# A change to a kernel

A Trainium2 kernel in Tile. Each change is traced through the code before it is run; then its result is given, and at the end why.

## The inputs

From the reference program:

~~~python
D_MODEL = 1024
BATCH = 1
SEQ = 256
DEPTH = 1
DEC_BATCH = 1
DEC_SEQ = 1024
PAST_LEN = 128
HEAD_DIM = 64
A_HEADS = 8
A_KV_HEADS = 2
A_WINDOW = 128
B_GROUPS = ((128, 1), (512, 4), (2048, 16))
B_HEADS_PER_GROUP = 4
B_HEADS = B_HEADS_PER_GROUP * len(B_GROUPS)
N_BIAS_HEADS = A_HEADS + B_HEADS
REL_BUCKETS = 32
REL_MAX_DISTANCE = 1024
D_FF = 4 * D_MODEL
A_Q = A_HEADS * HEAD_DIM
A_KV = A_KV_HEADS * HEAD_DIM
B_W = B_HEADS * HEAD_DIM
B_OUT = B_HEADS_PER_GROUP * HEAD_DIM
IN_COLS = A_Q + 2 * A_KV + 3 * B_W + 2 * D_MODEL
RMS_EPS = 1e-6
NEG_INF = -1e30
kernel_name = 'hybrid_gated_window_dilated_encoder'
_drawn_inputs = setup_inputs
def setup_inputs(seed: int = 0) -> dict:
    key = jax.random.key(seed)
    ks = jax.random.split(key, 14)
    def nrm(k, shape, scale):
        return scale * jax.random.normal(k, shape, jnp.float32)
    return {
        'x_prompt': nrm(ks[0], (BATCH, SEQ, D_MODEL), 1.0),
        'x_sample': nrm(ks[1], (DEC_BATCH, DEC_SEQ, D_MODEL), 1.0),
        'rel_bias': nrm(ks[2], (REL_BUCKETS, N_BIAS_HEADS), 0.5),
        'g_mix': 1.0 + nrm(ks[3], (DEPTH, D_MODEL), 0.05),
        'w_in': nrm(ks[4], (DEPTH, D_MODEL, IN_COLS), D_MODEL ** -0.5),
        'b_gate': nrm(ks[5], (DEPTH, 2 * D_MODEL), 0.1),
        'w_branch_a': nrm(ks[6], (DEPTH, A_Q, D_MODEL), A_Q ** -0.5),
        'w_branch_b': nrm(ks[7], (DEPTH, B_OUT, D_MODEL), B_OUT ** -0.5),
        'w_out': nrm(ks[8], (DEPTH, D_MODEL, D_MODEL), D_MODEL ** -0.5),
        'attn_sink': nrm(ks[9], (DEPTH, A_HEADS), 0.5),
        'g_mlp': 1.0 + nrm(ks[10], (DEPTH, D_MODEL), 0.05),
        'w_up': nrm(ks[11], (DEPTH, D_MODEL, D_FF), D_MODEL ** -0.5),
        'w_down': nrm(ks[12], (DEPTH, D_FF, D_MODEL), D_FF ** -0.5),
        'g_final': 1.0 + nrm(ks[13], (D_MODEL,), 0.05),
    }
def setup_inputs(seed=0):
    import zlib
    import numpy as np
    out = dict(_drawn_inputs(seed))
    spreads = {}
    factors = {'g_mix': 6.058, 'b_gate': 8.0, 'attn_sink': 8.0, 'g_mlp': 4.64}
    for name, (base, spread) in spreads.items():
        noise = np.random.default_rng([zlib.crc32(name.encode()), seed]).standard_normal(out[name].shape)
        drawn = base * np.exp(spread * noise) if base else spread * noise
        out[name] = __import__('jax').numpy.asarray(drawn.astype(out[name].dtype))
    for name, factor in factors.items():
        out[name] = (out[name] * factor).astype(out[name].dtype)
    return out
~~~

## The kernel

This version passes the check below. Parts that the changes do not touch are left out, as marked.

~~~python
from contextlib import ExitStack
import numpy as np
import concourse.bass as bass
import concourse.tile as tile
from concourse import mybir
from concourse._compat import with_exitstack
from concourse.masks import make_identity
F32 = mybir.dt.float32
F32R = mybir.dt.float32r
AF = mybir.ActivationFunctionType
ALU = mybir.AluOpType
P = 128
D = 1024
KC = D // P
# ... lines 15 to 21 left out
FF = 4 * D
# ... lines 23 to 27 left out
N_M, N_Q, N_W = 33, 8, 10
AHEAD = 1
TH = T // 2
A11, A12, S2, S3, S1, A22, S4 = range(7)
LINES = ((1, 128, 1, 0, AH, 512, 255), (1, 64, 1, AH, BH, 384, 191), (4, 64, 1, AH + BH, BH, 384, 191),
# ... lines 33 to 38 left out
HALVES = (slice(0, HD), slice(HD, P))
# ... lines 40 to 46 left out
    for step, window, same, _, _, length, zero in LINES:
# ... lines 48 to 56 left out
    tiles = []
# ... lines 58 to 78 left out
):
# ... lines 80 to 89 left out
    w_up3 = w_up[0].rearrange("(k p) n -> p k n", p=P)
# ... lines 91 to 93 left out
    small = ctx.enter_context(tc.tile_pool(name="small", bufs=4))
    slots = ctx.enter_context(tc.tile_pool(name="slots", bufs=N_M))
    psum = ctx.enter_context(tc.tile_pool(name="psum", bufs=1, space=PSUM))
    narrow, narrows = ExitStack(), []
    def slot(name, shape=(P, D), dt=F32):
        return slots.tile(list(shape), dt, name=name, tag="m", bufs=N_M)
    def wslot(name, shape=(P, D), dt=F32):
        return slots.tile(list(shape), dt, name=name, tag="w", bufs=N_W)
    def qslot(name, shape, dt=F32):
        return narrows[0].tile(list(shape), dt, name=name, tag="q", bufs=N_Q)
    def bank(tag, name=None):
        return psum.tile([P, 512], F32, name=name or tag, tag=tag, bufs={"mm": 3, "sc": 2, "pt": 2, "pv": 1}[tag])
# ... lines 106 to 130 left out
        def at(self, k, t0, n, nk=1):
# ... lines 132 to 138 left out
    def split(hi, lo, src):
        nc.scalar.activation(hi, src, AF.Copy)
        nc.vector.tensor_tensor(lo, src, hi.bitcast(F32), op=ALU.subtract)
# ... lines 142 to 147 left out
    def run(gen):
        for _ in gen:
            pass
    specs, ready = [], []
    def spec_cols(src, c):
        specs.append((src[:, :, c : c + P], (P, KC, P), wslot))
    for c in PLAIN:
        spec_cols(w_in3, OFF_G + P * c)
    for c in range(0, KC, 4):
        specs.append((w_b3[:, :, P * c : P * c + 4 * P], (P, 2, 4 * P), wslot))
    for c in range(0, KC, 2):
        specs.append((w_a3[:, :, P * c : P * c + 2 * P], (P, 4, 2 * P), wslot))
    n_out = len(specs)
    for h in range(2):
        for i in range(4):
            specs.append((w_out3[:, 2 * i : 2 * i + 2, 512 * h : 512 * h + 512], (P, 2, 512), wslot))
    specs[n_out + 2] = specs[n_out + 2][:2] + (slot,)
    taken, raws = [0], []
    def fetch():
        src, shape, _ = specs[len(raws)]
        raws.append(wslot("raw", shape))
        nc.sync.dma_start(raws[-1], src)
    def prepare(shared=False):
# ... lines 171 to 173 left out
        _, shape, make = specs[i]
        hi, lo = make("whi", shape, F32R), make("wlo", shape, F32R)
        nc.scalar.activation(hi, raws[i], AF.Copy)
        h = shape[1] // 2 if shared else shape[1]
        for eng, k in ((nc.vector, slice(0, h)), (nc.gpsimd, slice(h, shape[1]))):
            if k.start < k.stop:
                eng.tensor_tensor(lo[:, k], raws[i][:, k], hi[:, k].bitcast(F32), op=ALU.subtract)
        ready.append((hi, lo))
# ... lines 182 to 191 left out
    bg = const.tile([P, 2 * KC], F32, name="bg")
# ... lines 193 to 197 left out
    def copy(out, in_, scale=None):
        flip[0] ^= 1
        if flip[0]:
            nc.scalar.activation(out, in_, AF.Copy, scale=1.0 if scale is None else scale)
# ... lines 202 to 206 left out
    scr_b = [dram.tile([T, 2, ROW], F32, name=f"scr_b{g}_") for g in range(3)]
# ... lines 208 to 215 left out
    def line(i, make):
        h0, n, length, _ = LINES[i][3:]
        first = sum(x[5] for x in LINES[:i])
        hs = make("raw", n=2)[: BUCKETS + 1, :length]
# ... lines 220 to 222 left out
        ps = bank("mm", "line")
        nc.tensor.matmul(ps[:NH, :length], tab, hs, start=True, stop=True)
        ln = make("raw", n=2)[:NH, :length]
# ... lines 226 to 230 left out
        lines.append(wide)
        yield
    act = [[None, None] for _ in range(7)]
    hp, xn = {}, {}
    def split_steps(hi, lo, src):
        nc.scalar.activation(hi, src, AF.Copy)
        yield
        nc.vector.tensor_tensor(lo, src, hi.bitcast(F32), op=ALU.subtract)
        yield
    def halves(which, raw):
        for i in range(2):
            act[which][i] = slot("chi", (P, 2, 512), F32R), slot("clo", (P, 2, 512), F32R)
            yield from split_steps(*act[which][i], raw[i])
    def steps_of(gen, n):
        for _ in range(n):
            next(gen, None)
# ... lines 247 to 249 left out
    def turned(t, tags=("pt", "pt")):
        banks = []
        for h in range(2):
            ps = bank(tags[h], "tr")
            for i in range(4):
                k = 4 * h + i
                nc.tensor.transpose(ps[:, P * i : P * (i + 1)], xn[t][:, P * k : P * (k + 1)], ident)
            banks.append(ps.rearrange("p (i q) -> p i q", i=4))
        del xn[t]
        return banks
    def six(ps, lefts, rights, first, last, mid=None):
        seq = [x for (lh, ll), (rh, rl) in zip(lefts, rights) for x in ((rl, lh), (rh, ll), (rh, lh))]
        for i, (a, b) in enumerate(seq):
            nc.tensor.matmul(ps, a, b, start=first and i == 0, stop=last and i == len(seq) - 1,
# ... lines 264 to 266 left out
    def each(part, sub):
        hi, lo = part
        if sub is None:
            return [(hi[:, k, :], lo[:, k, :]) for k in range(KC)]
        if len(hi.shape) == 4:
            return [(hi[:, sub, k, :], lo[:, sub, k, :]) for k in range(4)]
        return [(hi[:, 4 * sub + k, :], lo[:, 4 * sub + k, :]) for k in range(4)]
    def seven(ps, which, right, sub, first=True, last=True, mid=None):
        six(ps, [left(which, k) for k in range(4)], each(right, sub), first, last, mid)
    def prompt(part, tag="pv", mid=None):
        ps = bank(tag)
        lefts = [(hp[k // 4][0][:, k % 4, :], hp[k // 4][1][:, k % 4, :]) for k in range(KC)]
        six(ps[:, :NP], lefts, each(part, None), True, True, mid)
        return ps
    def right_pair(cols, out, make=wslot):
        raw = [make("raw", (P, KC, P)) for _ in range(2)]
        for i in range(2):
            nc.sync.dma_start(raw[i], cols[i])
        yield
        b11, b21, b12, b22 = raw[0][:, :4], raw[0][:, 4:], raw[1][:, :4], raw[1][:, 4:]
        ta, tb = make("ta", (P, 2, 4, P)), make("tb", (P, 2, 4, P))
        nc.gpsimd.tensor_tensor(tb[:, 0], b12, b11, op=ALU.subtract)
        nc.gpsimd.tensor_tensor(ta[:, 1], b22, b12, op=ALU.subtract)
        nc.gpsimd.tensor_tensor(ta[:, 0], b22, tb[:, 0], op=ALU.subtract)
        nc.gpsimd.tensor_tensor(tb[:, 1], b21, ta[:, 0], op=ALU.subtract)
        yield
        for src, shape in ((raw[0], (P, KC, P)), (ta, (P, 2, 4, P)), (tb, (P, 2, 4, P)), (raw[1], (P, KC, P))):
            out.append((wslot("whi", shape, F32R), wslot("wlo", shape, F32R)))
            yield from split_steps(*out[-1], src)
    def then(*gens):
        for g in gens:
            yield from g
# ... lines 299 to 303 left out
    scr_g = [dram.tile([P, T], F32, name=f"scr_g{c}") for c in range(2 * KC)]
    scr_h = [dram.tile([P, 2, 2, 512], F32, name=f"scr_h{i}") for i in range(2)]
    shared = {}
    def load_unit(u):
# ... lines 308 to 311 left out
        if u % 2 == 0:
            kk = [slot("kk", (P, NS), F32R) for _ in range(2)]
# ... lines 314 to 318 left out
        st["q"] = [Pair(slot("q", (P, NS), F32R), None) for _ in range(2)]
# ... lines 320 to 362 left out
    def attention_b(make):
        order = [(g, i, t, tile) for i in range(2) for g in (2, 1, 0) for t, tile in enumerate(_group_tiles(g))]
        n = len(order)
        held, live, bias = {}, {}, {}
        def load(j):
            if j >= n:
                return
            g, i, t, (pieces, W, _) = order[j]
# ... lines 371 to 376 left out
        def load_v(j):
            if j >= n:
                return
            g, i, t, (pieces, W, _) = order[j]
            v = held[j][1] = make("v", (P, 2, P), n=4)
            for a, (_, _, _, ka) in enumerate(pieces):
                for k in range(W // P):
                    nc.sync.dma_start(v[:, a + k, :], values_rows(g, i, ka // P + k))
        def scores(j):
            g, i, t, (pieces, W, c0) = order[j]
            qk, _ = held[j]
# ... lines 388 to 392 left out
            for h in range(2):
                ps = bank("sc")
                rows = HALVES[h]
                for a, (p0, nq, _, _) in enumerate(pieces):
                    nc.tensor.matmul(ps[p0 : p0 + nq, :W], qk[rows, p0 : p0 + nq],
                                     qk[rows, P + P * a : P + P * a + W], start=True, stop=True)
                nc.vector.tensor_tensor_reduce(s[:, h, :W], ps[:, :W], b[:, h, :], 1.0, -3.0e38,
                                               op0=ALU.add, op1=ALU.max, accum_out=m[:, h : h + 1])
# ... lines 401 to 406 left out
        def transposes(j):
            W = order[j][3][1]
            s, o = live[j]
            pt = make("pt", (P, 4, P), n=2)
            ps = bank("pt")
# ... lines 412 to 415 left out
            copy(pt[:, :a, :], ps[:, : P * a].rearrange("p (i q) -> p i q", q=P))
            live[j] = pt, o
        def values_of(j):
            g, i, t, (pieces, W, _) = order[j]
            (pt, o), (_, v) = live.pop(j), held.pop(j)
            pv = bank("pv")
            for h in range(2):
                for a, (p0, nq, _, _) in enumerate(pieces):
                    for k in range(W // P):
                        nc.tensor.matmul(pv[p0 : p0 + nq, HD * h : HD * h + HD], pt[:, 2 * k + h, p0 : p0 + nq],
                                         v[:, a + k, HALVES[h]], start=k == 0, stop=k == W // P - 1)
            copy(o[:, : 2 * HD], pv[:, : 2 * HD])
            for p0, nq, qa, _ in pieces:
# ... lines 429 to 446 left out
    def entering():
# ... lines 448 to 451 left out
        unit0 = load_unit(0), load_bias(0, wslot)
# ... lines 453 to 463 left out
    def home(t, k):
        return (act[A11], act[A12], h21, act[A22])[2 * (t // 4) + k // 4][k % 4 // 2]
# ... lines 466 to 471 left out
    with ExitStack() as pre:
        late = pre.enter_context(tc.tile_pool(name="values", bufs=1))
        def own(name, shape, dt=F32, n=1):
            return late.tile(list(shape), dt, name=name, tag=name, bufs=n)
        xs, sds = {}, {}
        gm = slot("gm")
        NV = (512, 384)
# ... lines 479 to 482 left out
        def load_v(v, i):
            raw = v_raw[v, i] = slot("vraw", (P, 2, NV[v]))
            ks = slice(2 * i, 2 * i + 2)
            if v == 0:
                nc.sync.dma_start(raw, w_in3[:, ks, OFF_V : OFF_V + 512])
            else:
                nc.sync.dma_start(raw[:, :, :P], w_in3[:, ks, 640 : 640 + P])
                nc.sync.dma_start(raw[:, :, P:], w_in3[:, ks, OFF_V + 512 : OFF_V + 768])
        def split_v(v, i):
            if v == 0:
                hi, lo = wslot("vhi", (P, 2, 512), F32R), wslot("vlo", (P, 2, 512), F32R)
            else:
                hi, lo = own("v2", (P, 2, 384), F32R, 8), own("v2", (P, 2, 384), F32R, 8)
            split(hi, lo, v_raw.pop((v, i)))
# ... lines 497 to 503 left out
        def scale(t):
            rs = small.tile([P, 1], F32, name="rs")
            nc.vector.reciprocal(rs, sds.pop(t))
            nc.vector.scalar_tensor_tensor(xn[t], xs.pop(t), rs, gm, op0=ALU.mult, op1=ALU.mult)
        def two(name):
            return [slot(name, (P, 2, 512)) for _ in range(2)]
        def turn(t):
            if t in (0, 4):
                for x in (act[A11], act[A12]) if t == 0 else (h21, act[A22]):
# ... lines 513 to 517 left out
            banks = turned(t, ("pt", "sc"))
            yield
            jobs = []
            for h in range(2):
                if t >= 8:
                    cols = slice(P * (t - 8), P * (t - 7))
                    jobs.append((hp[h], cols, banks[h]))
                    continue
                cols = slice(P * (t % 4), P * (t % 4) + P)
                for i in range(2):
                    jobs.append((home(t, 4 * h + 2 * i), cols, banks[h][:, 2 * i : 2 * i + 2, :]))
            for (hi, _), cols, src in jobs:
                nc.scalar.activation(hi[:, :, cols], src, AF.Copy)
            for (hi, lo), cols, src in jobs:
                nc.vector.tensor_tensor(lo[:, :, cols], src, hi[:, :, cols].bitcast(F32), op=ALU.subtract)
# ... lines 533 to 535 left out
            if t == 0:
                raw[A11], raw[A12] = two("a11"), two("a12")
            if t == 4:
                raw[S1], raw[S3] = two("s1"), two("s3")
            for i in range(2):
                p0, p1 = (banks[h][:, 2 * i : 2 * i + 2, :] for h in range(2))
                if t < 4:
                    nc.scalar.activation(raw[A11][i][:, :, cols], p0, AF.Copy)
                    nc.scalar.activation(raw[A12][i][:, :, cols], p1, AF.Copy)
                else:
                    nc.vector.tensor_tensor(raw[S3][i][:, :, cols], raw[A11][i][:, :, cols], p0, op=ALU.subtract)
                    nc.vector.tensor_tensor(raw[S1][i][:, :, cols], raw[A11][i][:, :, cols],
                                            raw[S3][i][:, :, cols], op=ALU.subtract)
                    nc.vector.tensor_tensor(raw[S1][i][:, :, cols], raw[S1][i][:, :, cols], p1, op=ALU.add)
        raw = {}
        def values(t, v, ps, ks=range(KC)):
            n = NV[v]
            for k in ks:
                lh, ll = h_at(k, P * t, P)
                rh, rl = (x[:, k % 2, :] for x in v_parts[v, k // 2])
                for j, (a, b) in enumerate(((lh, rh), (lh, rl), (ll, rh))):
                    nc.tensor.matmul(ps[:, :n], a, b, start=k == 0 and j == 0, stop=k == KC - 1 and j == 2)
        def evac(t, v, ps):
# ... lines 559 to 562 left out
            else:
                nc.scalar.activation(vo, ps[:, : NV[v]], AF.Copy)
# ... lines 565 to 591 left out
        next(turns[0])
        square(1)
        scale(1)
        next(turns[0])
        split_v(0, 0)
        next(turns[1])
        split_v(0, 1)
        next(turns[1])
# ... lines 600 to 602 left out
        next(turns[0], None)
        split_v(0, 3)
        pss = [bank("mm", "v") for _ in range(2)]
        for i in range(4):
            for t in range(2):
                values(t, 0, pss[t], range(2 * i, 2 * i + 2))
            if i == 2:
                next(turns[2])
        next(turns[2])
        square(3)
        next(turns[1], None)
        scale(3)
        square(4)
        next(turns[2], None)
# ... lines 617 to 622 left out
        for t in range(2, NT):
            if t + 1 < NT:
                next(turns[t + 1])
                next(turns[t + 1])
# ... lines 627 to 630 left out
            if t + 1 < NT:
                next(turns[t + 1], None)
            if t < 6:
                split_v(1, t - 2)
            if t > 7:
                next(b0)
            ps = bank("mm", "v")
            values(t, 0, ps)
            evac(t, 0, ps)
        def more():
            for i in range(2):
                nc.vector.tensor_tensor(raw[A11][i], raw[S1][i], raw[A11][i], op=ALU.subtract)
                yield
                nc.vector.tensor_tensor(raw[A12][i], raw[A12][i], raw[A11][i], op=ALU.subtract)
                yield
            yield from b0
            for i, src in ((S2, raw[A11]), (S1, raw[S1]), (S3, raw[S3]), (S4, raw[A12])):
                yield from halves(i, src)
# ... lines 649 to 652 left out
        for t in (4, 5, 6, 7, 8, 9, 0, 1, 2, 3):
            ps = bank("mm", "v")
            values(t, 1, ps)
            steps_of(side, 3)
            evac(t, 1, ps)
        run(side)
    if True:
# ... lines 660 to 662 left out
        def stage(name, shape=(P, 512), dt=F32, n=1):
            pool = both if name in ("c", "z") else now[0]
            return pool.tile(list(shape), dt, name=name, tag=name, bufs=n)
        def store(dst, src):
            stores.append((ticks[0], dst, src))
        def flush(all_=False):
            while stores and (all_ or stores[0][0] + 1 < ticks[0]):
                nc.sync.dma_start(*stores.pop(0)[1:])
        class Rows:
            def __init__(self, dst, g, scale):
                self.dst, self.g, self.scale = dst, g, scale
            def begin(self):
                self.z = stage("long", (P, T), n=4)
# ... lines 676 to 681 left out
            def sum(self, t0, n, ps, other):
                out, a, b = self.views(t0, n, ps, other)
                nc.vector.scalar_tensor_tensor(out, a, self.scale, b, op0=ALU.mult, op1=ALU.add)
            def direct(self, t0, n, ps):
                out, a = self.views(t0, n, ps)
                nc.scalar.activation(out, a, AF.Copy, scale=self.scale)
            def store(self):
                store(self.dst, self.z)
        class Parts:
            def __init__(self, dst, scale):
                self.dst, self.scale = dst, scale
            def begin(self):
                self.z = [stage("long", (P, T), F32R, n=4) for _ in range(2)]
            def sum(self, t0, n, ps, other):
                raw = stage("raw", n=2)
                nc.vector.scalar_tensor_tensor(raw, ps, self.scale, other, op0=ALU.mult, op1=ALU.add)
                split(*(z[:, t0 : t0 + n] for z in self.z), raw)
            def direct(self, t0, n, ps):
                hi, lo = (z[:, t0 : t0 + n] for z in self.z)
                nc.scalar.activation(hi, ps[:, :n], AF.Copy, scale=self.scale)
                nc.vector.scalar_tensor_tensor(
                    lo, ps[:, :n], self.scale, hi.bitcast(F32), op0=ALU.mult, op1=ALU.subtract)
# ... lines 704 to 707 left out
        class Gate:
# ... lines 709 to 713 left out
            def sum(self, t0, n, ps, other):
                z = stage("z", n=2)
                nc.vector.tensor_tensor(z, ps, other, op=ALU.add)
                store(scr_g[self.c][:, t0 : t0 + n], z)
            def direct(self, t0, n, ps):
                z = stage("z", n=2)[:, :n]
                nc.scalar.activation(z, ps[:, :n], AF.Copy)
# ... lines 721 to 733 left out
        def pair(b, parts, cols, nxt, hooks, beside, late):
            one, two = (out_of(c) for c in cols)
            x, y = bank("mm", "x"), bank("mm", "y")
            np_ = []
            nb = right_pair([w_in3[:, :, c : c + P] for c in nxt], np_) if nxt else iter(())
            one.begin()
            seven(x, A11, parts[0], 0, last=False, mid=beside)
            c1 = stage("c", n=2)
            nc.scalar.activation(c1, x, AF.Copy, scale=one.scale)
            beside()
            steps_of(b, 2)
            seven(y, A12, parts[0], 1, mid=beside)
            one.sum(0, 512, y, c1)
            beside()
            steps_of(b, 2)
            pa = prompt(parts[0], "mm", beside)
            if not late:
                next(nb, None)
            next(hooks, None)
            one.direct(NS, NP, pa)
            beside()
            seven(x, S2, parts[1], 0, False, False, beside)
            c2 = stage("c", n=2)
            nc.scalar.activation(c2, x, AF.Copy, scale=one.scale)
            beside()
            steps_of(b, 2)
            if late:
                next(nb, None)
            z = bank("mm", "z")
            seven(z, S3, parts[1], 1, last=False, mid=beside)
            c7 = stage("c", n=2)
            nc.scalar.activation(c7, z, AF.Copy, scale=two.scale)
            two.begin()
            beside()
            next(hooks, None)
            seven(x, S1, parts[2], 0, False, False, beside)
            two.sum(512, 512, x, c7)
            beside()
            steps_of(nb, 3)
            next(hooks, None)
            seven(z, A22, parts[2], 1, False, mid=beside)
            one.sum(512, 512, z, c2)
            one.store()
            beside()
            next(hooks, None)
            seven(x, S4, parts[3], 1, False, mid=beside)
            two.direct(0, 512, x)
            beside()
            two.direct(NS, NP, prompt(parts[3], "mm", beside))
            two.store()
            beside()
            return nb, np_
        def tick():
# ... lines 787 to 789 left out
            while done_b[0] < STEPS_B and done_b[0] * (18 * (len(PAIRS) - MIXED) - 10) < STEPS_B * (n - 2):
                next(att_b, None)
# ... lines 792 to 794 left out
        for first, last, name in ((0, MIXED, "pairs"), (MIXED, len(PAIRS), "mixed")):
            with tc.tile_pool(name=name, bufs=1) as now[0]:
                if first:
                    att_b = attention_b(stage)
                for j in range(first, last):
                    if j == len(PAIRS) - 1:
                        hooks = entering()
                    else:
                        hooks = line(j, stage) if j < len(LINES) else iter(())
                    b, p = pair(b, p, PAIRS[j], PAIRS[j + 1] if j + 1 < len(PAIRS) else None, hooks, tick, first)
                run(att_b)
                flush(True)
    first_part.close()
    narrows.append(narrow.enter_context(tc.tile_pool(name="narrows", bufs=N_Q)))
    merged = {}
    if True:
        att_pool = ExitStack()
        att = att_pool.enter_context(tc.tile_pool(name="att", bufs=3))
        def a3(name, shape=(P, 2, 3 * P), n=3, dt=F32):
            return att.tile(list(shape), dt, name=name, tag=name, bufs=n)
        tiles = []
        for t in range(NT):
            s0, m = (0, 8) if t < 8 else (8, 2)
            lo, hi = max(t - 1, s0), min(t + 1, s0 + m - 1)
            tiles.append((lo, P * (hi - lo + 1), P * (lo - t + 1)))
        live, units = {}, {}
        def scores(u, t):
# ... lines 822 to 826 left out
            for h in range(2):
                ps = bank("sc")
# ... lines 829 to 831 left out
                nc.vector.tensor_tensor_reduce(
                    s[:, h, :W], ps[:, :W], bias[:, h, c0 : c0 + W], 1.0, -3.0e38,
                    op0=ALU.add, op1=ALU.max, accum_out=m[:, h : h + 1],
# ... lines 835 to 841 left out
        def transposes(u, t):
            W = tiles[t][1]
            s = live[u, t]
            pt = a3("pt", (P, 6, P), 2)
            jobs = [(b, h) for b in range(W // P) for h in range(2)]
            banks = []
            for i, (b, h) in enumerate(jobs):
                if i % 4 == 0:
                    banks.append((i, min(len(jobs), i + 4), bank("pt")))
                ps = banks[-1][2]
                nc.tensor.transpose(ps[:, P * (i % 4) : P * (i % 4) + P], s[:, h, P * b : P * b + P], ident)
            for i, e, ps in banks:
                copy(pt[:, i:e, :], ps[:, : P * (e - i)].rearrange("p (i q) -> p i q", q=P))
            live[u, t] = pt
        def values_of(u, t):
            lo, W, _ = tiles[t]
            pt = live.pop((u, t))
            v, rest = units[u][0]["v"]
            pv = bank("pv")
            for h in range(2):
                for b in range(W // P):
                    k = lo + b
                    src = v[:, k, HALVES[u // 2]] if k < 8 else rest[:, k - 8, HALVES[u // 2]]
                    nc.tensor.matmul(pv[:, HD * h : HD * h + HD], pt[:, 2 * b + h, :], src,
                                     start=b == 0, stop=b == W // P - 1)
            o = a3("o", (P, P), 4)
            copy(o, pv[:, :P])
            nc.gpsimd.dma_start(scr_o[t][:, P * u : P * u + P], o)
        def sums_a():
            sinks = nsink.unsqueeze(2).to_broadcast([P, AH, NT])
            nc.vector.tensor_tensor(nm_a, nm_a, sinks, op=ALU.subtract)
            nc.scalar.activation(nm_a, nm_a, AF.Exp)
            nc.vector.tensor_tensor(l_a, l_a, nm_a, op=ALU.add)
            nc.vector.reciprocal(l_a, l_a)
        def logits():
            for c in PLAIN:
                hi, lo = weight()
                for t0, n in BLOCKS[::2] + BLOCKS[1:2]:
                    ps = bank("mm")
                    yield from mm3(ps[:, :n], [((hi[:, k, :], lo[:, k, :]), h_at(k, t0, n)) for k in range(KC)])
                    z = wslot("gs", (P, 512))
                    copy(z[:, :n], ps[:, :n])
                    nc.sync.dma_start(scr_g[c][:, t0 : t0 + n], z[:, :n])
        def load_rows(i, t):
            r = rows_b[i, t] = wslot("r", (P, 2, 3, ROW))
# ... lines 887 to 902 left out
        def merge(i, t):
            r = rows_b.pop((i, t))
            nm, ls = r[:, :, :, 2 * HD : 2 * HD + 2], r[:, :, :, 2 * HD + 2 :]
            mm = small.tile([P, 2, 2], F32, name="mm_", tag="m")
            nc.vector.tensor_tensor(mm, nm[:, :, 0], nm[:, :, 1], op=ALU.min)
            nc.vector.tensor_tensor(mm, mm, nm[:, :, 2], op=ALU.min)
            e = small.tile([P, 2, 3, 2], F32, name="e", tag="e", bufs=2)
            nc.vector.tensor_tensor(e, mm.unsqueeze(2).to_broadcast([P, 2, 3, 2]), nm, op=ALU.subtract)
# ... lines 911 to 913 left out
            nc.vector.tensor_tensor(z[:, :, 0], z[:, :, 0], z[:, :, 1], op=ALU.add)
            nc.vector.tensor_tensor(z[:, :, 0], z[:, :, 0], z[:, :, 2], op=ALU.add)
# ... lines 916 to 925 left out
            nc.vector.tensor_tensor(m, r[:, :, 0, : 2 * HD], r[:, :, 1, : 2 * HD], op=ALU.add)
            nc.vector.tensor_tensor(m, m, r[:, :, 2, : 2 * HD], op=ALU.add)
            yield
        def merges_of(seq):
            load_rows(*seq[0])
            for n, x in enumerate(seq):
# ... lines 932 to 934 left out
                yield from merge(*x)
        rows_b = {}
    mT = Wide("mT", KC, F32, ())
    if True:
# ... lines 939 to 941 left out
        def turn_merged(t):
# ... lines 943 to 945 left out
            ps = bank("pt")
# ... lines 947 to 949 left out
            parts = []
            for j in range(2):
                hi, lo = (x.at(j, P * t, P).rearrange("p (q m) -> p q m", m=k) for x in (ob_hi, ob_lo))
                parts.append((hi, lo, ps[:, P * j : P * j + P].rearrange("p (m q) -> p q m", m=k)))
            banks_t["b", t] = parts
            for hi, _, src in parts:
                nc.scalar.activation(hi, src, AF.Copy)
        def low_b(t):
            for hi, lo, src in banks_t.pop(("b", t)):
                nc.vector.tensor_tensor(lo, src, hi.bitcast(F32), op=ALU.subtract)
# ... lines 960 to 966 left out
        def turn_a(t):
# ... lines 968 to 970 left out
            o = rows_o.pop(t)
            ps = bank("pt")
# ... lines 973 to 977 left out
            parts = [(o_hi.at(k, P * t, P, per), o_lo.at(k, P * t, P, per), p3[:, k : k + per, :])
                     for k in range(0, 4, per)]
            banks_t["a", t] = parts
            for hi, _, src in parts:
                nc.scalar.activation(hi, src, AF.Copy)
        def low_a(t):
            for hi, lo, src in banks_t.pop(("a", t)):
                nc.vector.tensor_tensor(lo, src, hi.bitcast(F32), op=ALU.subtract)
# ... lines 986 to 992 left out
        last = ExitStack()
        def tick(n):
            while done[0] * 120 < 31 * n and done[0] < 31:
                next(fill, None)
                done[0] += 1
            while done[1] * 96 < 41 * (n - 6):
                next(merges, None)
# ... lines 1000 to 1002 left out
        steps_of(fill, 6)
        for i in range(len(order) + 2):
            if i == 36:
                last.enter_context(tc.manual_schedule(engines=ALL))
# ... lines 1007 to 1010 left out
            if i < len(order):
                u, t = order[i]
                if t == 0 and u < 3:
                    units[u + 1] = load_unit(u + 1), load_bias(u + 1, lambda name, shape: a3(name, shape, 2))
                scores(u, t)
                tick(3 * i)
            else:
                next(fill)
# ... lines 1019 to 1023 left out
            if i >= len(order):
                next(fill)
# ... lines 1026 to 1030 left out
        run(merges)
# ... lines 1032 to 1034 left out
        jobs = [(x, b, c) for b in range(3) for x in "ba" for c in range(KC if x == "b" else 4)]
        jobs += [("a", b, c) for b in range(3) for c in range(4, KC)]
        sgs = {}
        def load_gate(i):
            if i < len(jobs):
# ... lines 1040 to 1045 left out
                nc.sync.dma_start(sgs[i], scr_g[c + KC * (x == "b")][:, t0 : t0 + n])
        def open_gate(i):
            if i < len(jobs):
                c = jobs[i][2] + KC * (jobs[i][0] == "b")
# ... lines 1050 to 1056 left out
        for i in range(4):
# ... lines 1058 to 1060 left out
            next(fill)
        run(fill)
# ... lines 1063 to 1071 left out
        for i, (x, b, c) in enumerate(jobs):
            t0, n = BLOCKS[b]
            if i == 40:
                last.close()
# ... lines 1076 to 1084 left out
                w_as[(5, 8, 33, 35).index(i)] = weight(0)
            elif i in (38, 40, 42, 44):
                prepare()
            hi, lo = w_bs[c // 4] if x == "b" else w_as[c // 2]
            per, src = (4, (ob_hi, ob_lo)) if x == "b" else (2, (o_hi, o_lo))
            cols = slice(P * (c % per), P * (c % per) + P)
            ps = bank("mm")
            run(mm3(ps[:, :n], [((hi[:, k, cols], lo[:, k, cols]), tuple(y.at(k, t0, n) for y in src))
                                for k in range(2 if x == "b" else 4)]))
            if (b, 0) not in mT.t:
                mT.block(b)
            m, sg = mT.at(c, t0, n), sgs.pop(i)
            if x == "b":
                nc.vector.tensor_tensor(m, ps[:, :n], sg, op=ALU.mult)
            else:
                nc.vector.tensor_tensor(sg, ps[:, :n], sg, op=ALU.mult)
                nc.vector.tensor_tensor(m, m, sg, op=ALU.add)
    att_pool.close()
    x2 = [slot(f"x2_{t}") for t in range(NT)]
    for t in range(NT):
# ... lines 1105 to 1116 stand in the diff
    def split_prompt():
        for h in range(2):
            hp[h] = slot("phi", (P, 4, NP), F32R), slot("plo", (P, 4, NP), F32R)
            split(*hp[h], hp_raw.pop(h))
    def turn_sample(t):
        half, cols = t // 4, slice(P * (t % 4), P * (t % 4) + P)
        if t % 4 == 0:
            for k in range(2):
                raws_h[half, k] = [slot("hraw", (P, 2, 512)) for _ in range(2)]
        banks = turned(t)
        yield
        for h in range(2):
            for i in range(2):
                nc.scalar.activation(raws_h[half, h][i][:, :, cols], banks[h][:, 2 * i : 2 * i + 2, :], AF.Copy)
    def combine():
        a11, a12, a21, a22 = raws_h[0, 0], raws_h[0, 1], raws_h[1, 0], raws_h[1, 1]
        s1 = [slot("s1", (P, 2, 512)) for _ in range(2)]
        s2 = [slot("s2", (P, 2, 512)) for _ in range(2)]
        combined.update({S1: s1, S2: s2, S3: a21, A22: a22, S4: a12})
        for q in (slice(0, 3 * P), slice(3 * P, 4 * P)):
            for i in range(2):
                nc.vector.tensor_tensor(s1[i][:, :, q], a21[i][:, :, q], a22[i][:, :, q], op=ALU.add)
                yield
                nc.vector.tensor_tensor(s2[i][:, :, q], s1[i][:, :, q], a11[i][:, :, q], op=ALU.subtract)
                yield
            for i in range(2):
# ... lines 1143 to 1154 stand in the diff
        late = pre.enter_context(tc.tile_pool(name="late", bufs=4))
        def lslot(name, shape=(P, D), dt=F32):
            return late.tile(list(shape), dt, name=name, tag="l4", bufs=6)
        for i in (4, 5, 6):
            specs[n_out + i] = specs[n_out + i][:2] + (lslot,)
        gm = slot("gm2")
        nc.sync.dma_start(gm, g_mlp[0].partition_broadcast(P))
        xn = {}
        p0 = []
        b0 = right_up(0, p0, slot)
        def ahead():
            yield from b0
            yield from halves(A11, raws_h[0, 0])
            yield from halves(A12, raws_h[0, 1])
        more, sums = ahead(), combine()
        for hh in range(2):
            sl = slice(512 * hh, 512 * hh + 512)
            ws = [weight(0) for _ in range(4)]
            parts = {}
            if hh:
                ctx.enter_context(tc.manual_schedule(engines=ALL))
            def part(t):
                if t >= NT:
                    return
                n = 2 if hh else KC
                mhi = [qslot("mhi", (P, n, P), F32R) if hh else slot("mhi", (P, n, P), F32R) for _ in range(KC // n)]
                mlo = slot("mlo", (P, KC, P), F32R)
                for c in range(0, KC, 2):
                    split(mhi[c // n][:, c % n : c % n + 2, :], mlo[:, c : c + 2, :], mT.at(c, P * t, P, 2))
                parts[t] = [(mhi[k // n][:, k % n, :], mlo[:, k, :]) for k in range(KC)]
            part(0)
            part(1)
            for t in range(NT):
                m = parts.pop(t)
                ps = bank("mm")
                run(mm3(ps, [(m[k], (ws[k // 2][0][:, k % 2, :], ws[k // 2][1][:, k % 2, :]))
                             for k in range(KC)]))
                if hh == 0:
                    nc.vector.tensor_tensor(x2[t][:, sl], x2[t][:, sl], ps, op=ALU.add)
# ... lines 1194 to 1196 left out
                    elif t in (6, 7):
                        next(more)
                    continue
                turning = (turn_sample if t < 9 else turn_prompt)(t - 1) if t else iter(())
                next(turning, None)
                nc.vector.tensor_tensor(x2[t][:, sl], x2[t][:, sl], ps, op=ALU.add)
                xn[t] = slot("xn", (P, D))
                ss = small.tile([P, 1], F32, name="ss")
                nc.scalar.activation(xn[t], x2[t], AF.Square, accum_out=ss)
                sd = small.tile([P, 1], F32, name="sd")
                nc.scalar.activation(sd, ss, AF.Sqrt, bias=eps, scale=1.0 / D)
                if 0 < t < 7:
                    next(more)
                steps_of(sums, (0, 1, 4)[max(t - 7, 0)])
                rs = small.tile([P, 1], F32, name="rs")
                nc.vector.reciprocal(rs, sd)
                nc.vector.scalar_tensor_tensor(xn[t], x2[t], rs, gm, op0=ALU.mult, op1=ALU.mult)
                nc.sync.dma_start(scr_x[t], x2[t])
                next(turning, None)
# ... lines 1216 to 1223 stand in the diff
    C11, C12, C21, C22 = range(4)
    TO = ((C22, C12), (C11,), (C12,), (C21, C22), (C12,), (C21,), (C11,))
    JOBS = [(n, 2 * p + i) for p in range(NG // 2) for n in range(7) for i in range(2)]
    class Down:
        def __init__(self):
            self.blocks, self.sums, self.raw, self.rights, self.lefts = {}, {}, {}, {}, {}
            self.t, self.tags, self.late, self.banks, self.rs = {}, 0, None, {}, {}
        def make(self, name, shape=(P, 2, 512), dt=F32):
            return self.late.tile(list(shape), dt, name=name, tag="l4", bufs=8)
        def block(self, g, k, h, make=wslot, queue=None):
            b = self.blocks[g, k, h] = [make("raw", (P, 2, 512)) for _ in range(2)]
            for i in range(2):
                j = 4 * g + 2 * i
                (queue or nc.sync).dma_start(b[i], w_down4[:, j : j + 2, k, 512 * h : 512 * h + 512])
        def loads(self, n, g):
            if n == 1:
                self.block(g, 1, 1, slot)
            elif n == 4:
                self.block(g, 1, 0, slot)
# ... lines 1243 to 1245 left out
        def combine(self, n, g):
            at = lambda k, h: self.blocks[g, k, h]
            if n == 0:
                self.t[g] = [slot("t1", (P, 2, 512)) for _ in range(2)]
# ... lines 1250 to 1258 left out
            for o, a, b in zip(*jobs):
                nc.gpsimd.tensor_tensor(o, a, b, op=ALU.subtract)
# ... lines 1261 to 1264 left out
        def right(self, n, g, make):
            out = []
            for src in self.source(n, g):
                hi, lo = make("dhi", (P, 2, 512), F32R), make("dlo", (P, 2, 512), F32R)
                split(hi, lo, src)
                out += [(hi[:, k, :], lo[:, k, :]) for k in range(2)]
            self.rights[n, g] = out
        def fetch(self, n, g):
            i = ORDER[n]
            raw = self.raw[n, g] = [slot("uraw", (P, 2, 512)) for _ in range(2)]
            for k in range(2):
                nc.sync.dma_start(raw[k], scr_u[g][:, i, 2 * k : 2 * k + 2, :512])
            raw.append(slot("uraw", (P, 4, P)))
            nc.sync.dma_start(raw[2], scr_u[g][:, i, :, 512:])
        def left(self, n, g, k):
            raw = self.raw[n, g][k]
            if k < 2:
                hi, lo = slot("uhi", (P, 2, 512), F32R), slot("ulo", (P, 2, 512), F32R)
            else:
                last = slot("up", (P, 2, 4, P), F32R)
                hi, lo = last[:, 0], last[:, 1]
            split(hi, lo, raw)
            self.lefts.setdefault((n, g), []).append((hi, lo))
# ... lines 1288 to 1293 left out
        def total(self, c, t):
            key, sub = ((c, t // 2), t % 2) if t < 4 else ((None, c // 2), c % 2)
            if key not in self.sums:
                self.sums[key] = slot("v", (P, 2, 512))
            return self.sums[key][:, sub, :]
# ... lines 1299 to 1302 left out
        def begin(self):
            self.block(0, 0, 0, wslot, nc.scalar)
# ... lines 1305 to 1341 left out
        def bank(self, n, t, first):
            if first and n not in (2, 3):
                tag = ("mm", "pt", "sc", "mm", "pt", "sc", "mm", "pv")[self.tags % 8]
                self.tags += 1
                self.banks[t] = bank(tag, "dn")
            return self.banks[t]
        def square(self, c, t):
            junk, row = wslot("junk", (P, 512)), self.row(c, t)
# ... lines 1350 to 1353 left out
        def spread(self, c, t):
            row = self.row(c, t)
            sq = self.sq[:, row, :]
            nc.vector.tensor_tensor(sq[:, 0:1], sq[:, 0:1], sq[:, 1:2], op=ALU.add)
            self.rs[row] = small.tile([P, 1], F32, name="sd")
            nc.scalar.activation(self.rs[row], sq[:, 0:1], AF.Sqrt, bias=eps, scale=1.0 / D)
        def scale(self, c, t):
# ... lines 1361 to 1364 left out
            nc.scalar.activation(b, b, AF.Copy, scale=rs)
# ... lines 1366 to 1368 left out
        def go(self):
            with tc.tile_pool(name="down", bufs=1) as self.late:
                for s, (n, g) in enumerate(JOBS):
                    if s == len(JOBS) - 14:
                        self.gf = wslot("gf")
# ... lines 1374 to 1377 left out
                    for t in range(5):
                        ps = self.bank(n, t, g % 2 == 0)
                        six(ps, self.rights[n, g], [self.at(n, g, t, k) for k in range(4)],
                            g % 2 == 0 and n not in (2, 3), g % 2 == 1 and n not in (1, 2))
                        next(side, None)
# ... lines 1383 to 1386 left out
                        for c in TO[n]:
                            v = self.total(c, t)
                            nc.vector.tensor_tensor(v, v, ps, op=ALU.add)
                        if g == NG - 1 and n in (3, 4):
                            self.square((C22, C12)[n - 3], t)
                        elif final is not None:
                            self.square(final, t)
                            if t:
                                self.spread(final, t - 1)
                    if final is not None:
                        self.spread(final, 4)
                        self.scale(final, 3)
                        self.scale(final, 4)
    with ExitStack() as pre:
        late = pre.enter_context(tc.tile_pool(name="stage", bufs=1))
        def stage(name, n, bufs=1):
            return late.tile([P, n], F32, name=name, tag=name, bufs=bufs)
        def relu2(out, ps):
            nc.scalar.activation(out, ps, AF.Relu)
            nc.scalar.activation(out, out, AF.Square)
# ... lines 1407 to 1438 stand in the diff
            next(hooks, None)
            seven(z, S3, parts[1], 1, last=False)
            c7 = stage("c7", 512)
# ... lines 1442 to 1464 stand in the diff
            return nb, np_
        def entering():
# ... lines 1467 to 1478 stand in the diff
        b = b0, p0
        down = Down()
        last = FF // P // 2 - 1
        for j in range(last + 1):
            b = up(j, *b, entering() if not j else down.begin() if j == last else iter(()))
    down.go()
_INS = ["x_prompt", "x_sample", "rel_bias", "g_mix", "w_in", "b_gate", "w_branch_a", "w_branch_b", "w_out",
        "attn_sink", "g_mlp", "w_up", "w_down", "g_final"]
_OUTS = [((1, NP, D), "float32"), ((1, NS, D), "float32")]
def kernel(**inputs):
    import concourse.bacc as bacc
    from concourse.bass_utils import run_bass_kernel_spmd
    nc = bacc.Bacc("TRN2", target_bir_lowering=False, num_devices=1)
    arrays, args = {}, []
    for name, a in [(n, inputs[n]) for n in _INS] + [("hot", _constants())]:
        a = np.ascontiguousarray(a)
        arrays[f"in_{name}_dram"] = a
        args.append(nc.dram_tensor(f"in_{name}_dram", a.shape, mybir.dt.from_np(a.dtype), kind="ExternalInput").ap())
    for i, (shape, dtype) in enumerate(_OUTS):
        dt = mybir.dt.from_np(np.dtype(dtype))
        args.append(nc.dram_tensor(f"out_{i}_dram", shape, dt, kind="ExternalOutput").ap())
# ... lines 1500 to 1503 left out
~~~

## The check

Each version is built for the chip and then run in the instruction-level simulator with its race detector on. The run must end, and the outputs must be finite and agree with the reference within bounds. A version can fail by a data race, a semaphore race, a deadlock, NaN or inf, wrong values, a read of memory that it has not written, or a refusal by the build. The simulator fills memory that was never written with NaN and refuses most reads of bytes that still belong to an earlier tile. Tile gives a tile its slot at its first write; tiles of one tag take their slots in the order in which the code first writes them, while other ready work may be reordered; a deadlock over slots is found when the kernel is built.

## Change 1, to the kernel above

~~~diff
--- before.py
+++ after.py
@@ -1105,12 +1105,12 @@
         nc.sync.dma_start(x2[t], x_rows(t))
     hp_raw = {}
     raws_h = {}
-    def turn_prompt(t):
+    def turn_prompt(t, tags=("pt", "pt")):
         if not hp_raw:
             for i in range(2):
                 hp_raw[i] = slot("praw", (P, 4, NP))
         cols = slice(P * (t - 8), P * (t - 7))
-        banks = turned(t)
+        banks = turned(t, tags)
         yield
         for h in range(2):
             nc.scalar.activation(hp_raw[h][:, :, cols], banks[h], AF.Copy)
@@ -1143,12 +1143,28 @@
                 nc.vector.tensor_tensor(a21[i][:, :, q], a11[i][:, :, q], a21[i][:, :, q], op=ALU.subtract)
                 yield
     combined = {}
-    def combine_last():
+    def combine_last(i):
         s2, a12 = combined[S2], combined[S4]
+        nc.vector.tensor_tensor(a12[i], a12[i], s2[i], op=ALU.subtract)
+    def second_pair(out):
+        raw = [wslot("raw", (P, KC, P)) for _ in range(2)]
         for i in range(2):
-            nc.vector.tensor_tensor(a12[i], a12[i], s2[i], op=ALU.subtract)
-            act[S4][i] = slot("chi", (P, 2, 512), F32R), slot("clo", (P, 2, 512), F32R)
-            split(*act[S4][i], a12[i])
+            nc.sync.dma_start(raw[i], w_up3[:, :, P * (2 + i) : P * (3 + i)])
+        yield
+        def parts(src):
+            out.append((wslot("whi", src.shape, F32R), wslot("wlo", src.shape, F32R)))
+            return split_steps(*out[-1], src)
+        yield from parts(raw[0])
+        b11, b21, b12, b22 = raw[0][:, :4], raw[0][:, 4:], raw[1][:, :4], raw[1][:, 4:]
+        ta, tb = wslot("ta", (P, 2, 4, P)), wslot("tb", (P, 2, 4, P))
+        nc.vector.tensor_tensor(tb[:, 0], b12, b11, op=ALU.subtract)
+        nc.vector.tensor_tensor(ta[:, 1], b22, b12, op=ALU.subtract)
+        nc.vector.tensor_tensor(ta[:, 0], b22, tb[:, 0], op=ALU.subtract)
+        yield
+        yield from parts(ta)
+        nc.vector.tensor_tensor(tb[:, 1], b21, ta[:, 0], op=ALU.subtract)
+        yield from parts(tb)
+        yield from parts(raw[1])
     def right_up(j, out, make=wslot):
         return right_pair([w_up3[:, :, c : c + P] for c in (2 * P * j, 2 * P * j + P)], out, make)
     with ExitStack() as pre:
@@ -1216,8 +1232,8 @@
                 part(t + 2)
                 steps_of(more, (1, 1, 1, 1, 1, 3, 2, 0, 0, 0)[t])
                 steps_of(sums, (2, 3)[t - 7] if 6 < t < 9 else 0)
+        run(sums)
         run(halves(S2, combined[S2]))
-        run(sums)
     narrow.close()
     NG = FF // P // 8
     ORDER = (S1, A11, S2, S3, S4, A22, A12)
@@ -1407,32 +1423,47 @@
         def relu2_sum(out, ps, other):
             nc.vector.tensor_tensor(out, ps, other, op=ALU.add)
             nc.vector.scalar_tensor_tensor(out, out, 0.0, out, op0=ALU.max, op1=ALU.mult)
+        opened = {}
+        def first_two(j, parts):
+            x, y = bank("mm", "x"), bank("pt", "y")
+            seven(x, A11, parts[0], 0, last=False)
+            c1 = stage("c7", 512)
+            nc.scalar.activation(c1, x, AF.Copy)
+            seven(y, A12, parts[0], 1)
+            opened[j] = x, y, c1
         def up(j, b, parts, hooks):
             def prompt_out(ps, dst):
                 for i, d in enumerate(dst):
                     relu2(d[:, 512:], ps[:, P * i : P * i + P])
             u = [stage(f"u{i}", TH) for i in range(7)]
             u11, u12, u22, u21 = u[A11], u[A12], u[A22], u[S3]
-            x, y, z = bank("mm", "x"), bank("pt", "y"), bank("sc", "z")
             nb = np_ = None
-            seven(x, A11, parts[0], 0, last=False)
-            c1 = stage("c1", 512)
-            nc.scalar.activation(c1, x, AF.Copy)
-            steps_of(b, 2)
-            next(hooks, None)
-            seven(y, A12, parts[0], 1)
-            relu2_sum(u11[:, :512], y, c1)
+            if j == 1:
+                x, y, c1 = opened.pop(j)
+                z = bank("sc", "z")
+            else:
+                x, y, z = bank("mm", "x"), bank("pt" if j else "sc", "y"), bank("sc", "z")
+                seven(x, A11, parts[0], 0, last=False)
+                c1 = stage("c1", 512)
+                nc.scalar.activation(c1, x, AF.Copy)
+                steps_of(b, 2)
+                next(hooks, None)
+                seven(y, A12, parts[0], 1)
+            if j > 1:
+                relu2_sum(u11[:, :512], y, c1)
             steps_of(b, 2)
             if j:
                 pa = prompt(parts[0])
             if j + 1 < FF // P // 2:
                 np_ = []
-                nb = right_up(j + 1, np_)
+                nb = right_up(j + 1, np_) if j else second_pair(np_)
                 next(nb)
             next(hooks, None)
             seven(x, S2, parts[1], 0, False, False)
             c2 = stage("c2", 512)
             nc.scalar.activation(c2, x, AF.Copy)
+            if j == 1:
+                relu2_sum(u11[:, :512], y, c1)
             if j:
                 prompt_out(pa, (u11, u21))
             steps_of(b, 2)
@@ -1442,23 +1473,34 @@
             nc.scalar.activation(c7, z, AF.Copy)
             next(hooks, None)
             seven(x, S1, parts[2], 0, False, False)
+            if not j:
+                steps_of(nb, 2)
             relu2_sum(u22[:, :512], x, c7)
             next(hooks, None)
-            if nb:
+            if j and nb:
                 steps_of(nb, 3)
             seven(z, A22, parts[2], 1, False)
-            relu2_sum(u21[:, :512], z, c2)
+            if j:
+                relu2_sum(u21[:, :512], z, c2)
             next(hooks, None)
+            if not j:
+                first_two(1, np_)
+                next(hooks, None)
+                relu2_sum(u11[:, :512], y, c1)
+                relu2_sum(u21[:, :512], z, c2)
             seven(x, S4, parts[3], 1, False)
             relu2(u12[:, :512], x)
             next(hooks, None)
             if not j:
+                steps_of(nb, 1)
                 prompt_out(prompt(parts[0]), (u11, u21))
-            prompt_out(prompt(parts[3]), (u12, u22))
-            nc.gpsimd.tensor_tensor(u[S1], u21, u22, op=ALU.add)
-            nc.gpsimd.tensor_tensor(u[S2], u[S1], u11, op=ALU.subtract)
-            nc.gpsimd.tensor_tensor(u[S3], u11, u21, op=ALU.subtract)
-            nc.gpsimd.tensor_tensor(u[S4], u12, u[S2], op=ALU.subtract)
+                steps_of(nb, 2)
+            prompt_out(prompt(parts[3], "pv" if j else "mm"), (u12, u22))
+            join = nc.gpsimd if j else nc.vector
+            join.tensor_tensor(u[S1], u21, u22, op=ALU.add)
+            join.tensor_tensor(u[S2], u[S1], u11, op=ALU.subtract)
+            join.tensor_tensor(u[S3], u11, u21, op=ALU.subtract)
+            join.tensor_tensor(u[S4], u12, u[S2], op=ALU.subtract)
             for i in (A11, S1, A22, S2, S3, A12, S4):
                 nc.sync.dma_start(scr_u[j // 4][:, i, j % 4, :], u[i])
             next(hooks, None)
@@ -1467,12 +1509,15 @@
             run(halves(S3, combined[S3]))
             yield
             run(turn_prompt(9))
+            combine_last(0)
+            yield
             run(halves(S1, combined[S1]))
             yield
             run(halves(A22, combined[A22]))
             yield
-            combine_last()
-            yield
+            yield
+            combine_last(1)
+            run(halves(S4, combined[S4]))
             yield
             split_prompt()
             yield
~~~

### Trace

1. The hunks in order.
 - `turn_prompt` gains `tags`, defaulting to ("pt", "pt"). No printed caller passes another value.
 - `combine_last` becomes per-index and no longer splits. New generator `second_pair` uses tag "w" and moves the subtractions from `nc.gpsimd` to `nc.vector`.
 - `run(sums)` moves ahead of `run(halves(S2, ...))`.
 - `first_two` opens j=1's x ("mm") and y ("pt") during j=0, with c1 in stage tag "c7". At j=0, y moves to "sc", and the u11 and u21 sums come later.
 - At j=0 the last prompt uses "mm" and the four joins run on VectorE.
 - `entering` is re-cut, and S4's split moves into it through `halves`.

2. Do the steps of `second_pair` line up with their readers? Its yields are: DMAs 1, raw[0] hi/lo 2, subtractions 1, ta hi/lo 2, tb 2, raw[1] 2, ten in all. Up(0) takes `next(nb)`, `steps_of(nb, 2)`, `steps_of(nb, 1)` and `steps_of(nb, 2)`, which is six.
 - `parts(raw[0])` appends when called, so `np_[0]` exists and both halves are written before `first_two(1, np_)`.
 - Up(1) runs `steps_of(b, 2)`, giving `tb[:, 1]` and tb's halves, before `seven(x, S2, parts[1]...)`. The ta pair dates from up(0).
 - A second `steps_of(b, 2)` gives raw[1]'s halves before parts[3] is used.
 - The list order raw0, ta, tb, raw1 matches `right_pair`, and columns 256 and 384 match `right_up(1)`. No operand is read before it is written.

3. Is the arithmetic of ta/tb kept? tb0 = b12-b11, ta1 = b22-b12, ta0 = b22-tb0 and tb1 = b21-ta0 are the same four formulas. ta is split before tb1, which only reads ta. All are SBUF fp32 operands from partition 0, legal on VectorE.

4. Does tag "w", 10 slots, jam under the manual schedule? `right_pair` always makes whi/wlo with `wslot`, so p0 holds 8 slots and the two raws fill 10.
 - raw[0]'s hi/lo come after S2 and S3, the last readers of parts[1], so 2 slots are free.
 - ta and tb are written after A22, the last reader of parts[2]. Live are parts[0] 2, parts[3] 2, raws 2 and np0 2; with ta and tb that is 10.
 - ta's hi/lo follow `prompt(parts[0])`, which frees parts[0]: 10 again.
 - In up(1), tb's hi/lo follow the last reader of parts[3], `prompt(parts[3], ... "mm")` in up(0), and `tb[:, 1]`, the last reader of raw[0] and ta: np0 2, np1 2, raw[1], tb and 2 new make 8.
 - After tb's split, raw0, ta and tb are dead, leaving 7 live. The next two raws make 9. raw[1]'s hi makes 10, and its lo takes a slot of parts[0], freed by `pa = prompt(parts[0])` issued earlier.
 Each wait points to an instruction issued earlier, so this count closes.

5. Do the PSUM banks fit? "mm" has 3: x of j=0, x of `first_two`, and the last prompt of j=0. "sc" has 2: y and z of j=0. Both are read by the delayed sums before j=1's z is first written. "pt" has 2: `turn_prompt(9)` takes both at hook 2 and its Copies empty them; y of j=1 comes much later and takes one, and j=2's y takes the other. "pv" is used by `prompt(parts[0])` alone at j=0. The early y and x are separate tiles, so an opening matmul's `first_mm` clear, which the Trainium skill's PSUM page gives as covering the bank, touches no other open group.

6. Can c1 in tag "c7" (bufs 1) block or be overwritten? At j=0, c7's last reader is `relu2_sum(u22[:, :512], x, c7)`, issued before `first_two`. At j=1, c1 is read by the `if j == 1` `relu2_sum`, issued after c2's copy and before the new c7 is written after S3. The release precedes the next write each way.

7. Are the hooks still aligned? `entering` now has seven segments: S3; turn 9 plus `combine_last(0)`; S1; A22; nothing; `combine_last(1)` plus S4; `split_prompt`. The calls in up(0) are: before y, after `next(nb)`, before S3, before S1, before A22, after A22, and inside `if not j` after `first_two`.
 - S3 lands at call 1, S1 at 3 before its use, A22 at 4.
 - S4 lands at 6, before `seven(x, S4...)`. hp lands at 7, before both prompts.
 - `prompt` at j=0 runs after call 7, so `hp` is filled.
 For the last j the `else` branch keeps the early hook, so `down.begin` receives as many calls as before.

8. Is a12 altered before A12's split has read it? `ahead` has 10 + 8 = 18 steps. The printed calls give 2 in the first half, 6 from `if 0 < t < 7` and 10 from the tuple, total 18. A12's last lo is issued inside the t loop, ahead of `combine_last(0)`. s2 is whole because `run(sums)` precedes both `halves(S2)` and the subtraction.

9. Does tag "m" (33) still suffice? After A22, six act pairs hold 24 slots, with a12, s2 and praw at 2 each: 30. `combine_last(1)` frees s2 before S4 allocates, so 28 + 4 = 32 before the a12 releases are counted. Then 28 act + 2 praw = 30; phi/plo for h=0 make 32, praw[0] is released (31), and h=1 makes 33. That equals N_M exactly, in the same allocation order as earlier, and the earlier s2 release only helps. S2 after `run(sums)` likewise finds a11 already released.

10. Do the delayed sums lose data? z receives its last matmul in A22, and `first_two` writes other tiles, so `z + c2` is unaltered. c2's next writer is j=1. The y and c1 of j=0 keep their own tiles ("sc", "c1"). x of j=0 is read by u22's sum before S4 accumulates into it, the VectorE read having been issued first.

11. Does the in-order issue form a cycle across engines? PE's `first_two` needs raw[0]'s hi (ScalarE) and lo (VectorE). Those wait on the DMA and on S2/S3, earlier on PE. The c1 copy waits on PE's A11 products and on u22's sum, both earlier. ta/tb on VectorE wait on A22. The VectorE joins follow both `prompt_out` writes, and the u DMAs follow the joins. Every edge goes backwards in issue order.

12. Weighing: no step yields a failure. The riskiest new access is `first_two(1, np_)` reading `np_[0]` and taking a third use of the tight pools. `steps_of(nb, 2)` ahead of it, with the slots of parts[1] already released, closes it. The remaining risk is the exact fit of 10 "w" and 33 "m" slots. The forecast is a pass.

Verdict before the run: it passes the check (chance of passing: 88 in 100).

### Result

The version passed the check. It also gave the right result on a Trainium2 chip.

## Why change 1 passed

A near version deadlocked:

~~~text
DeadlockException: Deadlock detected!
Tile c1_9927 (needed by I-9928, InstActivation from kernel.py::1431) is waiting for a slot of tag 'c1' (without tag= or offset=, a tile's tag is its name) of pool 'stage' (bufs=1); all of that tag's slots are held by c1_9791.
If the tiles on a line above must be live at the same time, raise bufs= for their tag or give some of them another tag.
  line 1545, in kernel: with tile.TileContext(nc) as tc:
~~~

From that version to this one:

~~~diff
--- before.py
+++ after.py
@@ -1428,5 +1428,5 @@
             x, y = bank("mm", "x"), bank("pt", "y")
             seven(x, A11, parts[0], 0, last=False)
-            c1 = stage("c1", 512)
+            c1 = stage("c7", 512)
             nc.scalar.activation(c1, x, AF.Copy)
             seven(y, A12, parts[0], 1)
~~~

The tightest place is the new `first_two(1, np_)` inside j=0. At that point the `c1` of j=0, written into stage tag "c1" (`bufs=1`), still has a reader to come. `relu2_sum(u11[:, :512], y, c1)` now stands after `first_two` and `next(hooks, None)`. The line that keeps it right is `c1 = stage("c7", 512)`. The earlier tile of tag "c7" had its last reader, `relu2_sum(u22[:, :512], x, c7)`, before `first_two`. At j=1 the carried tile is read by `if j == 1: relu2_sum(...)` before the next "c7" tile is written after S3.

The near version differs only in that line. Its message says `c1_9927`, needed by activation I-9928, waits for tag 'c1' of pool 'stage' (bufs=1), held by `c1_9791`, likely the `c1` of j=0.

The message does not name the releasing read. Likely it is the delayed u11 sum. On VectorE that sum stands behind the subtractions of `split_prompt`, which need ScalarE copies queued behind the blocked activation, under the printed `tc.manual_schedule(engines=ALL)`.

The rule, from the message and from the check's slot rule: a one-slot tag's next tile cannot be written until the earlier tile's readers are done.

The trace in hindsight. Step 6 decided it: it names the last reader of "c7" before `first_two` and the j=1 read before the next "c7" write.

One false count stands in step 9: "a12, s2 and praw at 2 each: 30". After A22, `combine_last(0)` has already made the last printed read of `s2[0]`, so s2 holds 1 slot and the sum is 29. The later 28, 32 and 33 recount correctly, so the fit stands.

The recounts of step 2 (ten yields, six taken), step 4 (10 slots), step 7 (seven segments on the first seven of nine `next(hooks, None)` calls in up(0); its list omits the last two, which find no work left) and step 8 (18 steps) hold. Step 8 leans in part on left-out lines of the first half. The result settles the doubt over the exact fit of the "w" and "m" slots.

To carry over. When work of the next trip is opened inside the current one and a read of the current tile is moved past it, check for each one-slot tag that the earlier tile's last reader is issued before the new tile's first write.
